# A change to a kernel

A Trainium2 kernel in raw Bass. Each change is traced through the code before it is run; then its result is given, and at the end why.

## The inputs

From the reference program:

~~~python
D_MODEL = 1024
BATCH = 1
SEQ = 1024
DEPTH = 2
DEC_BATCH = 8
DEC_SEQ = 4
PAST_LEN = 256
PAGE_SIZE = 128
N_A_LAYERS = DEPTH // 2
N_B_LAYERS = DEPTH - N_A_LAYERS
D_RNN = D_MODEL
N_LRU_BLOCKS = 8
LRU_BLOCK = D_RNN // N_LRU_BLOCKS
LRU_C = 8.0
CONV_A_WIDTH = 4
N_HEADS = 16
HEAD_DIM = D_MODEL // N_HEADS
D_FF = 3 * D_MODEL
CONV_F_WIDTH = 3
Q_BLOCK = 128
FORGET_BIAS_OFFSET = 3.0
RMS_EPS = 1e-6
kernel_name = "yoco_hawk_fox_convffn_step"
~~~

The reference program's inputs, by name, type and shape:

~~~text
x_prompt: float32 [1, 1024, 1024]
x_sample: float32 [8, 4, 1024]
cache_k: float32 [20, 128, 16, 64]
cache_v: float32 [20, 128, 16, 64]
cache_logf: float32 [20, 128, 16]
state_lru_h: float32 [1, 8, 1024]
state_lru_conv: float32 [1, 8, 3, 1024]
state_ffn_conv: float32 [2, 8, 2, 3072]
page_table: int32 [8, 2]
norm_a_g: float32 [1, 1024]
w_a_in: float32 [1, 1024, 2048]
conv_a_w: float32 [1, 4, 1024]
conv_a_b: float32 [1, 1024]
w_a_gate: float32 [1, 8, 128, 256]
b_a_gate: float32 [1, 8, 256]
lru_lambda: float32 [1, 1024]
w_a_out: float32 [1, 1024, 1024]
norm_f_g: float32 [2, 1024]
w_f_in: float32 [2, 1024, 6144]
conv_f_w: float32 [2, 3, 3072]
conv_f_b: float32 [2, 3072]
w_f_out: float32 [2, 3072, 1024]
norm_kv_g: float32 [1024]
w_kv: float32 [1024, 2064]
b_forget: float32 [16]
norm_b_g: float32 [1, 1024]
w_q: float32 [1, 1024, 1024]
w_o: float32 [1, 1024, 1024]
norm_out_g: float32 [1024]
~~~

## The kernel

This version passes the check below. Parts that the changes do not touch are left out, as marked.

~~~python
from contextlib import ExitStack
import numpy as np
import concourse.bass as bass
from concourse import mybir
F32 = mybir.dt.float32
F32R = mybir.dt.float32r
BF16 = mybir.dt.bfloat16
I32 = mybir.dt.int32
ALU = mybir.AluOpType
ACT = mybir.ActivationFunctionType
P = 128
D = 1024
KT = D // P
# ... lines 14 to 62 left out
def hybrid_step_kernel(nc, ins, outs):
    ctx = ExitStack()
    with ctx:
# ... lines 66 to 287 left out
        def load_weights(sp, src, first, per=0, step=0):
# ... lines 289 to 297 left out
        def hi_weights(act, first, per=0, step=0):
            first, per, step = fixed(first, per, step)
            if first >= J_END:
                return
            J, par, (n, gained) = first + per * step, first % 2, shape_of(first)
            if gained:
                act.wait_ge(w_gained, J - J_FG + 1)
            else:
                act.wait_ge(raw_ld[par], 16 * (first // 2 + 1 + per // 2 * step))
            wait(act, job_done, J - 1)
            if first == J_FG:
                nc.scalar.activation(gate_rows(0), gate_raw(), ACT.Copy).then_inc(w_hi, 1)
                return
            nc.scalar.activation(WH[:, par, 0:n], WR[:, par, 0:n], ACT.Copy).then_inc(w_hi, 1)
        def lo_weights(dve, first, per=0, step=0):
            first, per, step = fixed(first, per, step)
            if first >= J_END:
                return
            J, par, (n, _) = first + per * step, first % 2, shape_of(first)
            dve.wait_ge(w_hi, J + 1)
            if first == J_FG:
                nc.vector.tensor_tensor(gate_rows(GLO), gate_raw(), gate_rows(0).bitcast(F32),
                                        ALU.subtract).then_inc(w_ready, 1)
                return
            nc.vector.tensor_tensor(WL[:, par, 0:n], WR[:, par, 0:n], WH[:, par, 0:n].bitcast(F32),
                                    ALU.subtract).then_inc(w_ready, 1)
# ... lines 324 to 332 left out
        def job(pe, first, per, step, xh, xl, nk=KT, before_k=None, after_k=None, m=P, freed=None):
# ... lines 334 to 336 left out
            for k in range(nk):
# ... lines 338 to 342 left out
                elif freed is not None:
# ... lines 344 to 348 left out
        def split_hi(act, p, d, ready, value, gain=None, split=True):
# ... lines 350 to 352 left out
            elif split:
# ... lines 354 to 410 left out
        def _(sp):
# ... lines 412 to 501 left out
            def pair(c, t):
# ... lines 503 to 539 left out
                elif not last:
# ... lines 541 to 562 left out
            sp.wait_ge(lf_out, 16)
        @block.gpsimd
        def _(pool):
            nc.gpsimd.memset(rcol[:, :], 1.0).then_inc(a_pad, 1)
            nc.gpsimd.memset(RB[:, :, 0:WA - 1], 0.0).then_inc(a_pad, 1)
            nc.gpsimd.memset(aS[:, :, :, 0:1], 0.0).then_inc(a_pad, 1)
            pool.wait_ge(const_ld, 64)
            def conv_rows(n):
                wait(pool, xc_done, 2 * (n - 1))
                nc.gpsimd.tensor_copy(windows(RB[:, n % 2, :], WA - 1 + SEQ, DS + WA - 1)[:, :, 0:WA - 1],
                                      cst[:, n, :, :]).then_inc(a_win, 1)
            conv_rows(0)
            conv_rows(1)
            for n in range(KT):
                pool.wait_ge(acc_read, rec_job(n) + 1)
                nc.gpsimd.tensor_copy(cop[:, n, :], RB[:, n % 2, SEQ:SEQ + WA - 1]).then_inc(a_rows, 1)
                nc.gpsimd.tensor_copy(cos[:, n, :, :],
                                      windows(RB[:, n % 2, :], WA - 1 + SEQ, DS + WA - 1)[:, :, DS:]
                                      ).then_inc(a_rows, 1)
                if n + 2 < KT:
                    conv_rows(n + 2)
            sum_squares(pool, 1)
            pool.wait_ge(job_done, J_F0)
            nc.gpsimd.memset(GB[:, 0:WF - 1], 0.0).then_inc(f_pad, 1)
            def gain(first, per=0, t=0):
                par, (n, _) = first % 2, shape_of(first)
                w = WR[:, par, 0:n].rearrange("p (k m) -> p k m", k=KT)
                g = gains[:, 3 if first >= J_QKV and (first - J_QKV) % 3 == 0 else 2, :]
                pool.wait_ge(raw_ld[par], 16 * (first // 2 + 1 + per // 2 * t))
                nc.gpsimd.tensor_tensor(w, w, g.unsqueeze(2).to_broadcast([P, KT, n // KT]),
                                        ALU.mult).then_inc(w_gained, 1)
            for d in range(1, KT):
                if d >= KT - 2:
                    gain(J_FG + d - (KT - 2))
                add_square(pool, 2, d)
            gain(J_QKV + 1)
            nc.gpsimd.memset(ON16[:, :], 1.0).then_inc(fg_one, 1)
            pool.wait_ge(b_const, 16 * B_CONSTS)
            pool.wait_ge(ones_ld, 48)
            nc.gpsimd.tensor_copy(identB[:, :], ident[:, :]).then_inc(mask_ready, 1)
            nc.gpsimd.tensor_copy(maskB[:, :], maskF[:, :]).then_inc(mask_ready, 1)
            gain(J_QKV + 2)
            gain(J_QKV + 3)
            def pair(c, t):
                if c == 0:
                    pool.wait_ge(df_mm, 1)
                else:
                    wait_apart(pool, pv_done, PVS * c - 1 + 2 * PVS * t, zero_seen)
                for g in range(NPG):
                    nc.gpsimd.memset(PTX[g], 0.0).then_inc(ptx_zero, 1)
                for r in (4, 5, 6):
                    if J_QKV + 3 * c + r < J_O:
                        gain(J_QKV + 3 * c + r, 6, t)
            over_pairs(pair)
            sum_squares(pool, 3)
            pool.wait_ge(job_done, J_F1)
            nc.gpsimd.memset(GB[:, 0:WF - 1], 0.0).then_inc(f_pad, 1)
        @block.scalar
        def _(act):
            act.wait_ge(a_pad, 1)
            nc.scalar.activation(rcol[:, 9:10], rcol[:, 10:11], ACT.Sqrt).then_inc(root_ready, 1)
            act.wait_ge(gain_ld, 16)
            for d in range(KT):
                act.wait_ge(x_ld[d], 16)
                nc.scalar.activation(YH[:, d, :], X[:, d, :], ACT.Identity,
                                     scale=gains[:, 0, d:d + 1]).then_inc(x_hi, 1)
                nc.scalar.activation(SQ[d], X[:, d, :], ACT.Square).then_inc(sq_done, 1)
                if d < 2:
                    hi_weights(act, d)
            act.wait_ge(gw_ld, 16)
            nc.scalar.activation(GWH[:, :, :], GWR[:, :, :], ACT.Copy).then_inc(gw_hi, 1)
            act.wait_ge(ones_ld, 48)
            for func, n in ((ACT.Exp, 1), (ACT.Ln, 2)):
                act.wait_ge(lam_step, n)
                nc.scalar.activation(clam[:, :, 0], clam[:, :, 0], func,
                                     bias=(0.0 if func == ACT.Exp else cvec[:, 1:2])).then_inc(lam_step, 1)
            nc.scalar.activation(rcol[:, 11:12], rcol[:, 10:11], ACT.Sqrt).then_inc(root_ready, 1)
            act.wait_ge(col_done, 1)
# ... lines 641 to 646 stand in the diff
                act.wait_ge(xc_done, 2 * (n + 1))
                wait(act, gate_mm, 3 * n)
                nc.scalar.activation(XCH[:, :], XC[:, n % 2, 0:T], ACT.Copy).then_inc(xc_hi, 1)
            def gate_sigmoids(n, between=None):
                if n >= 2:
                    act.wait_ge(scan_done, n - 1)
                for c in range(3):
                    if between and c:
                        between(c)
                    act.wait_ge(gate_mm, 3 * n + c + 1)
                    for bank, out, bias in ((6, GR, 5), (7, GI, 6)):
                        nc.scalar.activation(out[:, n % 2, c * CH:(c + 1) * CH], psum[:, bank, 0:CH],
                                             ACT.Sigmoid, bias=apar[:, n, bias:bias + 1]).then_inc(gate_rd, 1)
            def gate_tanh(n):
                act.wait_ge(gate_rd, 6 * (n + 1))
                act.wait_ge(lam_step, 5)
                nc.scalar.activation(TM[:, n % 2, :], GR[:, n % 2, :], ACT.Tanh,
                                     scale=clam[:, n, 1:2]).then_inc(tanh_done, 1)
            def gate_exp(n):
                nc.scalar.activation(GR[:, n % 2, :], GR[:, n % 2, :], ACT.Exp,
                                     scale=clam[:, n, 0:1]).then_inc(a0_done, 1)
            def coefficients(n, weights=None):
                act.wait_ge(mm2_done, n + 1)
                nc.scalar.activation(GR[:, n % 2, :], GR[:, n % 2, :], ACT.Sqrt,
                                     scale=-1.0).then_inc(root_done, 1)
                if weights is not None:
                    hi_weights(act, weights)
                nc.scalar.activation(TM[:, n % 2, 0:SEQ], TM[:, n % 2, 0:SEQ], ACT.Identity,
                                     bias=cvec[:, 1:2], scale=-1.0).then_inc(a_done, 1)
                nc.scalar.activation(aS[:, n, :, 1:], TM[:, n % 2, SEQ:T].rearrange("p (b r) -> p b r", r=DS),
                                     ACT.Identity, bias=cvec[:, 1:2], scale=-1.0).then_inc(a_done, 1)
            def branch(n):
                act.wait_ge(acc_read, branch_job(n) + 1)
                nc.scalar.activation(U[:, n % 2, :], U[:, n % 2, :], ACT.Gelu_apprx_tanh).then_inc(br_gelu, 1)
                if 0 < n < KT - 1:
                    nc.scalar.activation(rcol[:, 11:12], rcol[:, 10:11], ACT.Sigmoid)
            def y_split_hi(n):
                if n < KT - 1:
                    act.wait_ge(x_free, n + 1)
                else:
# ... lines 687 to 693 stand in the diff
            conv_hi(1)
            gate_tanh(0)
            gate_exp(0)
            hi_weights(act, branch_job(0) + 2)
            gate_sigmoids(1)
            hi_weights(act, rec_job(2) + 2)
            coefficients(0)
            branch(0)
            for n in range(1, KT - 1):
                if n > 1:
                    gate_sigmoids(n)
                gate_tanh(n)
                if n > 1:
                    hi_weights(act, rec_job(n + 1) + 2)
                gate_exp(n)
                conv_hi(n + 1)
                coefficients(n, branch_job(n) + 2)
                branch(n)
            for n in range(2):
                y_split_hi(n)
            gate_sigmoids(KT - 1, lambda c: y_split_hi(c + 1))
            y_split_hi(4)
            gate_tanh(KT - 1)
            gate_exp(KT - 1)
            y_split_hi(5)
            y_split_hi(6)
            hi_weights(act, J_AOUT + 1)
            coefficients(KT - 1)
            branch(KT - 1)
            y_split_hi(KT - 1)
            act.wait_ge(a_rows, 2 * KT)
            for d in range(KT):
                hi_weights(act, J_AOUT + d + 2)
                split_hi(act, 1, d, acc_read, J_AOUT + d + 1, gain=1)
            root(act, 1)
            def conv_rows(f):
                nc.scalar.activation(windows(GB[:, :], WF - 1 + SEQ, DS + WF - 1)[:, :, 0:WF - 1],
                                     fst[:, f, :, :], ACT.Copy).then_inc(f_win, 1)
            def ffn(L, step, last):
                first = (J_F0, J_F1)[L]
                act.wait_ge(f_par, 32 * (L * FSTEPS + step + 1))
                conv_rows(0)
                for j in range(FJ):
                    f = j // 2
                    F = L * FSTEPS * FT + f + FT * step
                    hi_weights(act, first + j + 2, FJ, step)
                    if j < 2 * FT and j % 2 == 0:
                        act.wait_ge(f_c3, 2 * F + 2)
                        nc.scalar.activation(CB[:, f % 2, 0:T], CB[:, f % 2, 0:T],
                                             ACT.Gelu_apprx_tanh).then_inc(f_gelu, 1)
                        if f == 0:
                            wait(act, f_out, 32 * (L * FSTEPS + step))
                        nc.scalar.activation(fop[:, f, :], GB[:, SEQ:SEQ + WF - 1], ACT.Copy).then_inc(f_rows, 1)
                        nc.scalar.activation(fos[:, f, :, :],
                                             windows(GB[:, :], WF - 1 + SEQ, DS + WF - 1)[:, :, DS:],
                                             ACT.Copy).then_inc(f_rows, 1)
                        if f + 1 < FT:
                            conv_rows(f + 1)
                    elif j < 2 * FT:
                        act.wait_ge(h_done, F + 1)
                        nc.scalar.activation(FYH[:, f, :], U[:, f % 2, :], ACT.Copy).then_inc(h_hi, 1)
                    elif last and j < FJ - 1 + (L == 0):
                        d = j - 2 * FT
                        if L == 1 and d == 0:
                            nc.scalar.activation(rcol[:, 12:13], rcol[:, 10:11], ACT.Sqrt).then_inc(y_root, 1)
                        split_hi(act, 2 + 2 * L, d, acc_read, first + j + 1 + FJ * step, split=(L == 0))
            def ffn_layer(L):
                act.wait_ge(job_done, (J_F0, J_F1)[L])
                ffn(L, 0, False)
                for step in range(1, FSTEPS - 1):
                    ffn(L, step, False)
                ffn(L, FSTEPS - 1, True)
            ffn_layer(0)
            root(act, 2)
            hi_weights(act, J_FG + 2)
            act.wait_ge(fg_step, 2)
            nc.scalar.activation(VS[0:NH, :], VS[0:NH, :], ACT.Exp).then_inc(fg_act, 1)
            act.wait_ge(fg_act, 1)
            nc.scalar.activation(VS[0:NH, :], VS[0:NH, :], ACT.Ln, bias=cvec[0:NH, 1:2]).then_inc(fg_act, 1)
            hi_weights(act, J_FG + 3)
            hi_weights(act, J_FG + 4)
# ... lines 775 to 793 left out
            def pair(c, t):
# ... lines 795 to 800 left out
                for v in range(UNITS + 3):
# ... lines 802 to 813 left out
                    if c == NHP - 1 and v == UNITS + 1:
# ... lines 815 to 817 left out
                        hi_weights(act, J_LATE + 1)
# ... lines 819 to 846 left out
                    elif 2 <= v <= UNITS:
# ... lines 848 to 861 left out
                    if v in HI_SLOTS and c < NHP - 1:
                        hi_weights(act, *jq(4 + HI_SLOTS.index(v)))
                    if c == NHP - 1 and v == 1:
                        o_split_hi(HK - 1)
                    if c == NHP - 1 and v in LAST_HI:
                        hi_weights(act, J_O + 1 + LAST_HI.index(v))
# ... lines 868 to 871 left out
            def o_split_hi(d):
                nc.scalar.activation(yo(d, 0), X[:, d, :], ACT.Copy).then_inc(o_hi, 1)
            act.wait_ge(x_out, 16 * KT)
            over_pairs(pair)
            act.wait_ge(pv_done, PVS * NHP)
            act.wait_ge(v_out, 16 * NHP)
            act.wait_ge(o_half, PVS * NHP)
            act.wait_ge(o_read, NQB * NHP)
            o_split_hi(KT - 1)
            for d in range(KT):
                hi_weights(act, J_LATE + d + 2)
                split_hi(act, 3, d, acc_read, J_LATE + d + 1, gain=4)
            root(act, 3)
            ffn_layer(1)
            def y_sqrt(c):
                act.wait_ge(y_col, c + 1)
                full = 3 if c < 2 else 2
                col = 3 * c
                bank = psum[:, 6 + c % 2, :]
                nc.scalar.activation(rcol[:, col:col + full], bank[:, col:col + full], ACT.Sqrt,
                                     bias=cvec[:, 0:1]).then_inc(y_root, 1)
                if full < 3:
                    nc.scalar.activation(rcol[0:NS, 8:9], bank[0:NS, 8:9], ACT.Sqrt,
                                         bias=cvec[0:NS, 0:1]).then_inc(y_root, 1)
            for c, (a, b) in enumerate(YCHUNKS):
                act.wait_ge(y_evicted, c + 1)
                act.wait_ge(sq_sum, 7 * 3 + 5)
                nc.scalar.activation(U[:, 1, a:b], X[:, KT - 1, a:b], ACT.Square).then_inc(y_squared, 1)
                if c == 1:
                    y_sqrt(0)
                    y_sqrt(1)
            y_sqrt(2)
        @block.tensor
        def _(pe):
            def stream_ready(p):
                return lambda k: pe.wait_ge(x_lo, KT * p + k + 1)
            def gate_chunk(n, c):
                if c == 0:
                    pe.wait_ge(xc_lo, n + 1)
                    if n == 0:
                        pe.wait_ge(gw_lo, 1)
                        pe.wait_ge(rs_act, 1)
                        pe.wait_ge(rs_dve, 2)
                wait(pe, gate_rd, 2 * (3 * n + c))
                cols = slice(c * CH, (c + 1) * CH)
                for g in range(2):
                    wh, wl = GWH[:, n, g * P:(g + 1) * P], GWL[:, n, g * P:(g + 1) * P]
                    nc.tensor.matmul(psum[:, 6 + g, 0:CH], wh, XCH[:, cols], start=True, stop=False)
                    nc.tensor.matmul(psum[:, 6 + g, 0:CH], wh, XCL[:, cols], start=False, stop=False)
                    mm = nc.tensor.matmul(psum[:, 6 + g, 0:CH], wl, XCH[:, cols], start=False, stop=True)
                mm.then_inc(gate_mm, 1)
            for k in range(KT - 1):
                pe.wait_ge(x_lo, k + 1)
                for J in range(2):
                    if k == 0:
                        pe.wait_ge(w_ready, J + 1)
                    if J == 0 or k < KT - 2:
                        k_step(k, J, J, YH, YL, KT)
            pe.wait_ge(x_lo, KT)
            k_step(KT - 1, 0, 0, YH, YL, KT).then_inc(job_done, 1)
            pe.wait_ge(ones_ld, 48)
            pe.wait_ge(sq_acc, KT - 1)
            for i in range(9):
                m = min(P, T - P * i)
                mm = nc.tensor.matmul(psum[0:m, 6, i:i + 1], SQ[0][:, P * i:P * i + m], ones[:, 0:1],
                                      start=(i == 0), stop=(i == 8), skip_group_check=True)
            mm.then_inc(col_done, 1)
            k_step(KT - 2, 1, 1, YH, YL, KT)
            pe.wait_ge(rc_ready, 1)
            for i in range(8):
                mm = nc.tensor.transpose(psum[:, 7 - i // 4, P * (i % 4):P * (i % 4 + 1)],
                                         rcol[:, i:i + 1].to_broadcast([P, P]), ident[:, :])
                if i % 4 == 3:
                    mm.then_inc(rs_t, 1)
            nc.tensor.transpose(psum[:, 2, CH:CH + NS], rcol[0:NS, 8:9].to_broadcast([NS, P]),
                                ident[0:NS, 0:NS]).then_inc(rs_t, 1)
            k_step(KT - 1, 1, 1, YH, YL, KT).then_inc(job_done, 1)
            for J in range(2, J_AOUT):
# ... lines 950 to 956 stand in the diff
            for J in (J_AOUT, J_AOUT + 1):
                pe.wait_ge(w_ready, J + 1)
                pe.wait_ge(acc_read, J - 1)
# ... lines 960 to 966 stand in the diff
            k_step(KT - 1, (J_AOUT + 1) % 2, (J_AOUT + 1) % 2, YH, YL, KT).then_inc(job_done, 1)
            for J in range(J_AOUT + 2, J_F0):
                job(pe, J, 0, 0, YH, YL)
            def ffn(L, step, head=False, tail=False):
                first = (J_F0, J_F1)[L]
                for j in range(2 * FT):
                    job(pe, first + j, FJ, step, XH, XL,
                        before_k=stream_ready(1 + 2 * L) if head and j == 0 else None)
                    if head and j == 0:
                        mean_square(pe, 1 + 2 * L)
                for d in range(KT - (L == 1 and tail)):
                    hidden = (lambda k: pe.wait_ge(h_lo, L * FSTEPS * FT + k + 1 + FT * step)) if d == 0 else None
                    job(pe, first + 2 * FT + d, FJ, step, FYH, FYL, nk=FT, before_k=hidden)
            def ffn_layer(L):
                ffn(L, 0, head=True)
                for step in range(1, FSTEPS - 1):
                    ffn(L, step)
                ffn(L, FSTEPS - 1, tail=True)
            ffn_layer(0)
            pe.wait_ge(w_ready, J_FG + 1)
            pe.wait_ge(acc_read, J_FG - 1)
            for k in range(KT):
                stream_ready(2)(k)
                w = WH[:, J_FG % 2, k * (GLO + NH):(k + 1) * (GLO + NH)]
                for y, part in ((XH, 0), (XL, 1)):
                    for ch in range(3):
                        mm = nc.tensor.matmul(psum[0:GLO + NH, ch, 0:CH], w, y[:, k, ch * CH:(ch + 1) * CH],
                                              start=(k == 0 and part == 0), stop=(k == KT - 1 and part == 1),
                                              skip_group_check=True)
            mm.then_inc(job_done, 1)
            mean_square(pe, 2)
            job(pe, J_QKV, 0, 0, XH, XL)
            job(pe, J_QKV + 1, 0, 0, XH, XL)
            pe.wait_ge(lf_ready, 1)
            pe.wait_ge(sqrt_done, 6)
            nc.tensor.transpose(psum[0:NS, 7, 0:NH], VS[0:NH, SEQ:T], ident[0:NH, 0:NH]).then_inc(lnt, 1)
            def decay_rows(k):
                if k != KT - 2:
                    return
                pe.wait_ge(acc_read, J_QKV + 2)
                pe.wait_ge(b_const, 16 * B_CONSTS)
                pe.wait_ge(lnx, 1)
                nc.tensor.matmul(S_ps[:, 0:DK], LP[:, 0, :, :].rearrange("p b h -> p (b h)"), C0[:, :],
                                 start=True, stop=False, skip_group_check=True)
                nc.tensor.matmul(S_ps[:, 0:DK], LP[:, 1, :, :].rearrange("p b h -> p (b h)"), C1[:, :],
                                 start=False, stop=False, skip_group_check=True)
                nc.tensor.matmul(S_ps[:, 0:DK], LNX[:, :, :].rearrange("p b h -> p (b h)"), CN[:, :],
                                 start=False, stop=True, skip_group_check=True).then_inc(df_mm, 1)
            job(pe, J_QKV + 2, 0, 0, XH, XL, before_k=decay_rows)
            def pair(c, t):
                u0, last = UNITS * c + 2 * UNITS * t, c == NHP - 1
                steps = [(n, k) for n in range(3 * EARLY if last else len(CHUNKS)) for k in range(HK if last else KT)]
                def bank_free(n):
                    if n < 2:
                        pe.wait_ge(acc_read, J_QKV + 3 * (c + 1) + 6 * t)
                    elif n % 3 == 1:
                        pe.wait_ge(acc_read, J_QKV + 3 * (c + 1) + n // 3 + 6 * t)
                    else:
                        pe.wait_ge(qkv_rd, 6 * c + 2 * ((n - 2) // 3) + (n - 2) % 3 + 1 + 12 * t)
                def project():
                    n, k = steps.pop(0)
                    r, ch = (n // 3, n % 3) if last else CHUNKS[n]
                    nk = HK if last else KT
                    first = J_QKV + 3 * (c + 1) + r
                    if n % 3 == 0 and k == 0:
                        pe.wait_ge(w_ready, first + 1 + 6 * t)
                    if k == 0:
                        bank_free(n)
                    wh = WH[:, first % 2, k * P:(k + 1) * P]
                    wl = WL[:, first % 2, k * P:(k + 1) * P]
                    if last and n == 0:
                        pe.wait_ge(o_lo, k + 1)
                    yh, yl = (yo(k, 0), yo(k, 1)) if last else (XH[:, k, :], XL[:, k, :])
                    for w, y, part in ((wh, yh, 0), (wh, yl, 1), (wl, yh, 2)):
                        mm = nc.tensor.matmul(A_ps[(c + n) % 2], w, y[:, ch * CH:(ch + 1) * CH],
                                              start=(k == 0 and part == 0), stop=(k == nk - 1 and part == 2),
                                              skip_group_check=True)
                    if k == nk - 1:
# ... lines 1045 to 1128 left out
                def product(d):
# ... lines 1130 to 1134 left out
                    elif c or d:
# ... lines 1136 to 1147 left out
                for v in range(UNITS + 2):
# ... lines 1149 to 1156 left out
                    elif v >= 4 and v % 2 == 0:
# ... lines 1158 to 1171 left out
                                              skip_group_check=True)
                if k == KT - 1:
                    mm.then_inc(job_done, 1)
            over_pairs(pair)
            pe.wait_ge(w_ready, J_LATE + 1)
            pe.wait_ge(s_read, UNITS * NHP)
            for k in range(KT - 1):
                o_step(0, k, (0, 1))
            pe.wait_ge(o_read, NQB * NHP)
            for k in range(KT - 1):
                o_step(0, k, (2,))
            o_step(0, KT - 1, (0, 1, 2))
            for d in range(1, KT):
                pe.wait_ge(w_ready, J_LATE + d + 1)
                pe.wait_ge(acc_read, J_LATE + d - 1)
                for k in range(0 if d < KT - EARLY else HK, KT):
                    o_step(d, k, (0, 1, 2))
            ffn_layer(1)
            J, par = J_END - 1, (J_END - 1) % 2
            def y_columns(c):
                pe.wait_ge(y_summed, c + 1)
                a, b = YCHUNKS[c]
                tiles = range(a // P, (b + P - 1) // P)
                for i in tiles:
                    m = min(P, b - P * i)
                    mm = nc.tensor.matmul(psum[0:m, 6 + c % 2, i:i + 1], RS[:, P * i:P * i + m], ones[:, 0:1],
                                          start=(i == tiles[0]), stop=(i == tiles[-1]), skip_group_check=True)
                mm.then_inc(y_col, 1)
            def y_spread(c):
                pe.wait_ge(y_rcol, c + 1)
                a, b = YCHUNKS[c]
                for i in range(a // P, (b + P - 1) // P):
                    m = min(P, b - P * i)
                    mm = nc.tensor.transpose(psum[:, 3 * (1 - par) + c, P * i - a:P * i - a + m],
                                             rcol[0:m, i:i + 1].to_broadcast([m, P]), ident[0:m, 0:m])
                mm.then_inc(y_rs, 1)
            pe.wait_ge(w_ready, J + 1)
            pe.wait_ge(acc_read, J - 1)
            for c, (a, b) in enumerate(YCHUNKS):
                for k in range(FT):
                    wh, wl = WH[:, par, k * P:(k + 1) * P], WL[:, par, k * P:(k + 1) * P]
                    for w, h, part in ((wh, FYH, 0), (wh, FYL, 1), (wl, FYH, 2)):
                        mm = nc.tensor.matmul(psum[:, 3 * par + c, 0:b - a], w, h[:, k, a:b],
                                              start=(k == 0 and part == 0), stop=(k == FT - 1 and part == 2),
                                              skip_group_check=True)
                    if k == FT - 1:
                        mm.then_inc(y_mm, 1)
                    if c == 2 and k == 1:
                        y_spread(0)
                    if c > 0 and k == FT - 2:
                        y_columns(c - 1)
            y_spread(1)
            y_columns(2)
            y_spread(2)
        @block.vector
        def _(dve):
            for d in range(KT):
                dve.wait_ge(x_hi, d + 1)
                nc.vector.scalar_tensor_tensor(YL[:, d, :], X[:, d, :], gains[:, 0, d:d + 1],
                                               YH[:, d, :].bitcast(F32), ALU.mult, ALU.subtract).then_inc(x_lo, 1)
                if d < 2:
                    lo_weights(dve, d)
                if d > 0:
                    dve.wait_ge(sq_done, d + 1)
                    wait(dve, sq_acc, d - 1)
                    nc.vector.tensor_tensor(SQ[0], SQ[0], SQ[d], ALU.add).then_inc(sq_acc, 1)
                if d == KT - 2:
                    dve.wait_ge(const_ld, 64)
                    nc.vector.scalar_tensor_tensor(clam[:, :, 0], apar[:, :, 7], -1.0, apar[:, :, 7],
                                                   ALU.mult, ALU.min).then_inc(lam_step, 1)
            dve.wait_ge(gw_hi, 1)
            nc.vector.tensor_tensor(GWL[:, :, :], GWR[:, :, :], GWH[:, :, :].bitcast(F32),
                                    ALU.subtract).then_inc(gw_lo, 1)
            dve.wait_ge(lam_step, 3)
            nc.vector.scalar_tensor_tensor(clam[:, :, 1], apar[:, :, 7], 0.0, clam[:, :, 0],
                                           ALU.min, ALU.subtract).then_inc(lam_step, 1)
            dve.wait_ge(lam_step, 4)
            nc.vector.tensor_scalar(clam[:, :, 0], clam[:, :, 1], 8.0, None, ALU.mult)
# ... lines 1250 to 1255 stand in the diff
            nc.vector.tensor_copy(RS[:, SEQ:T], psum[:, 2, CH:CH + NS]).then_inc(rs_dve, 1)
            dve.wait_ge(rs_act, 1)
            dve.wait_ge(rs_dve, 2)
            def rec_in(n):
                J, b = rec_job(n), n % 2
                dve.wait_ge(job_done, J + 1)
# ... lines 1262 to 1268 stand in the diff
                    dve.wait_ge(a_pad, 3)
                    dve.wait_ge(gw_lo, 1)
                if n >= 2:
                    dve.wait_ge(ix_done, n - 1)
                dve.wait_ge(a_win, n + 1)
                dve.wait_ge(acc_read, rec_job(n) + 1)
                nc.vector.tensor_scalar(XC[:, b, 0:CW], RB[:, b, 3:RW], apar[:, n, 3:4], apar[:, n, 4:5],
                                        ALU.mult, ALU.add).then_inc(a_conv, 1)
                for s in (2, 1):
                    dve.wait_ge(a_conv, 3 * n + 3 - s)
                    nc.vector.scalar_tensor_tensor(XC[:, b, 0:CW], RB[:, b, s:s + CW], apar[:, n, s:s + 1],
                                                   XC[:, b, 0:CW], ALU.mult, ALU.add).then_inc(a_conv, 1)
                dve.wait_ge(a_conv, 3 * n + 3)
                nc.vector.scalar_tensor_tensor(XC[:, b, 0:SEQ], RB[:, b, 0:SEQ], apar[:, n, 0:1],
                                               XC[:, b, 0:SEQ], ALU.mult, ALU.add).then_inc(xc_done, 1)
                nc.vector.scalar_tensor_tensor(
                    XC[:, b, SEQ:T].rearrange("p (b r) -> p b r", r=DS),
                    windows(RB[:, b, :], SEQ + 3, DS + 3)[:, :, 0:DS], apar[:, n, 0:1],
                    windows(XC[:, b, :], SEQ + 3, DS + 3)[:, :, 0:DS],
                    ALU.mult, ALU.add).then_inc(xc_done, 1)
            def conv_lo(n):
                dve.wait_ge(xc_hi, n + 1)
                nc.vector.tensor_tensor(XCL[:, :], XC[:, n % 2, 0:T], XCH[:, :].bitcast(F32),
                                        ALU.subtract).then_inc(xc_lo, 1)
            def complement(n):
                dve.wait_ge(tanh_done, n + 1)
                dve.wait_ge(a0_done, n + 1)
                nc.vector.scalar_tensor_tensor(TM[:, n % 2, :], GR[:, n % 2, :], 1.0, TM[:, n % 2, :],
                                               ALU.add, ALU.mult).then_inc(m_done, 1)
            def minus_square(n):
                dve.wait_ge(m_done, n + 1)
                nc.vector.scalar_tensor_tensor(GR[:, n % 2, :], TM[:, n % 2, :], 2.0, TM[:, n % 2, :],
                                               ALU.subtract, ALU.mult).then_inc(mm2_done, 1)
            def i_times_xc(n):
                dve.wait_ge(gate_rd, 6 * (n + 1))
                nc.vector.tensor_tensor(GI[:, n % 2, :], GI[:, n % 2, :], XC[:, n % 2, 0:T],
                                        ALU.mult).then_inc(ix_done, 1)
            def branch_scaled(n):
                J = branch_job(n)
                dve.wait_ge(job_done, J + 1)
                scaled(dve, J % 2, U[:, n % 2, :]).then_inc(acc_read, 1)
            def branch_in(n):
                branch_scaled(n)
                lo_weights(dve, branch_job(n) + 2)
            def state(n):
                b = n % 2
                dve.wait_ge(root_done, n + 1)
                dve.wait_ge(ix_done, n + 1)
                nc.vector.tensor_tensor(GI[:, b, 0:SEQ], GI[:, b, 0:SEQ], GR[:, b, 0:SEQ], ALU.mult).then_inc(b_done, 1)
                nc.vector.tensor_tensor(bS[:, n, :, 1:], GI[:, b, SEQ:T].rearrange("p (b r) -> p b r", r=DS),
                                        GR[:, b, SEQ:T].rearrange("p (b r) -> p b r", r=DS), ALU.mult).then_inc(b_done, 1)
                dve.wait_ge(a_done, 2 * (n + 1))
                dve.wait_ge(b_done, 2 * (n + 1))
                nc.vector.tensor_tensor_scan(X[:, n, 0:SEQ], TM[:, b, 0:SEQ], GI[:, b, 0:SEQ], 0.0,
                                             ALU.mult, ALU.add).then_inc(scan_done, 1)
                own = [t[:, n, :, :].rearrange("p b r -> p (b r)") for t in (bS, aS)]
                nc.vector.tensor_tensor_scan(own[0], own[1], own[0], 0.0, ALU.mult, ALU.add).then_inc(hs_done, 1)
                dve.wait_ge(scan_done, n + 1)
                nc.vector.tensor_copy(hl[:, n, 0:1], X[:, n, SEQ - 1:SEQ]).then_inc(h_dec, 1)
                dve.wait_ge(hs_done, n + 1)
                nc.vector.tensor_copy(hl[:, n, 1:], bS[:, n, :, DS]).then_inc(h_dec, 1)
            def branch_y(n):
                b = n % 2
                dve.wait_ge(br_gelu, n + 1)
                dve.wait_ge(h_dec, 2 * (n + 1))
                nc.vector.tensor_tensor(X[:, n, 0:SEQ], U[:, b, 0:SEQ], X[:, n, 0:SEQ], ALU.mult).then_inc(y_done, 1)
                nc.vector.tensor_tensor(X[:, n, SEQ:T].rearrange("p (b r) -> p b r", r=DS),
                                        U[:, b, SEQ:T].rearrange("p (b r) -> p b r", r=DS),
                                        bS[:, n, :, 1:], ALU.mult).then_inc(y_done, 1)
            def y_split_lo(n):
                dve.wait_ge(y_hi, n + 1)
                nc.vector.tensor_tensor(YL[:, n, :], X[:, n, :], YH[:, n, :].bitcast(F32),
                                        ALU.subtract).then_inc(y_lo, 1)
            rec_in(0)
            conv(0)
            rec_in(1)
            conv_lo(0)
            conv(1)
            conv_lo(1)
            complement(0)
            minus_square(0)
            i_times_xc(0)
            branch_in(0)
            rec_in(2)
            conv(2)
            state(0)
            branch_y(0)
            for n in range(1, KT - 1):
                if n > 1:
                    rec_in(n + 1)
                    conv(n + 1)
                complement(n)
                minus_square(n)
                conv_lo(n + 1)
                i_times_xc(n)
                branch_in(n)
                state(n)
                branch_y(n)
            for n in range(5):
                y_split_lo(n)
# ... lines 1369 to 1376 stand in the diff
            branch_y(KT - 1)
            y_split_lo(KT - 1)
            for d in range(KT):
                J = J_AOUT + d
                dve.wait_ge(job_done, J + 1)
                dve.wait_ge(x_ld[d], 32)
                nc.vector.tensor_tensor(thirds(X[:, d, :]), acc(J % 2), thirds(X[:, d, :]),
                                        ALU.add).then_inc(acc_read, 1)
                lo_weights(dve, J + 2)
                split_lo(dve, 1, d, gain=1)
            inverse(dve, 1)
            def ffn(L, step, last):
                first = (J_F0, J_F1)[L]
                def y_add(d):
                    dve.wait_ge(sq_done, KT * 4 + d + 1)
                    if d >= 2:
                        dve.wait_ge(sq_sum, 7 * 3 + d - 1)
                    nc.vector.tensor_tensor(RS[:, :], RS[:, :], square_to(d), ALU.add).then_inc(sq_sum, 1)
                def hidden_lo(f):
                    dve.wait_ge(h_hi, L * FSTEPS * FT + f + 1 + FT * step)
                    nc.vector.tensor_tensor(FYL[:, f, :], U[:, f % 2, :], FYH[:, f, :].bitcast(F32),
                                            ALU.subtract).then_inc(h_lo, 1)
                for j in range(FJ - (last and L == 1)):
                    J, slot, f = first + j + FJ * step, (first + j) % 2, j // 2
                    F = L * FSTEPS * FT + f + FT * step
                    dve.wait_ge(job_done, J + 1)
                    if j < 2 * FT and j % 2 == 0:
                        wait(dve, f_rows, 2 * F)
                        scaled_in(dve, slot, GB, WF - 1, DS + WF - 1).then_inc(acc_read, 1)
                        if f > 0:
                            hidden_lo(f - 1)
                        lo_weights(dve, first + j + 2, FJ, step)
                        c = f % 2
                        dve.wait_ge(f_pad, L + 1)
                        dve.wait_ge(f_win, F + 1)
                        dve.wait_ge(acc_read, J + 1)
                        nc.vector.tensor_scalar(CB[:, c, 0:FW], GB[:, 2:GW], fpar[:, f, 2:3], fpar[:, f, 3:4],
                                                ALU.mult, ALU.add).then_inc(f_c1, 1)
                        dve.wait_ge(f_c1, F + 1)
                        nc.vector.scalar_tensor_tensor(CB[:, c, 0:FW], GB[:, 1:1 + FW], fpar[:, f, 1:2],
                                                       CB[:, c, 0:FW], ALU.mult, ALU.add).then_inc(f_c2, 1)
                        dve.wait_ge(f_c2, F + 1)
                        nc.vector.scalar_tensor_tensor(CB[:, c, 0:SEQ], GB[:, 0:SEQ], fpar[:, f, 0:1],
                                                       CB[:, c, 0:SEQ], ALU.mult, ALU.add).then_inc(f_c3, 1)
                        nc.vector.scalar_tensor_tensor(
                            CB[:, c, SEQ:T].rearrange("p (b r) -> p b r", r=DS),
                            windows(GB[:, :], SEQ + 2, DS + 2)[:, :, 0:DS], fpar[:, f, 0:1],
                            windows(CB[:, c, :], SEQ + 2, DS + 2)[:, :, 0:DS],
                            ALU.mult, ALU.add).then_inc(f_c3, 1)
                    elif j < 2 * FT:
                        wait(dve, h_lo, F - 1)
                        scaled(dve, slot, U[:, f % 2, :]).then_inc(acc_read, 1)
                        lo_weights(dve, first + j + 2, FJ, step)
                        dve.wait_ge(f_gelu, F + 1)
                        dve.wait_ge(acc_read, J + 1)
                        nc.vector.tensor_tensor(U[:, f % 2, :], U[:, f % 2, :], CB[:, f % 2, 0:T],
                                                ALU.mult).then_inc(h_done, 1)
                        if f == FT - 1:
                            hidden_lo(f)
                    else:
                        d = j - 2 * FT
                        nc.vector.tensor_tensor(thirds(X[:, d, :]), acc(slot), thirds(X[:, d, :]),
                                                ALU.add).then_inc(acc_read, 1)
                        lo_weights(dve, first + j + 2, FJ, step)
                        if last and L == 0:
                            split_lo(dve, 2, d)
                        if last and L == 1 and d > 1:
                            y_add(d - 1)
                if last and L == 1:
                    y_add(KT - 2)
            def ffn_layer(L):
                ffn(L, 0, False)
                for step in range(1, FSTEPS - 1):
                    ffn(L, step, False)
                ffn(L, FSTEPS - 1, True)
            ffn_layer(0)
            inverse(dve, 2)
            lo_weights(dve, J_FG + 2)
# ... lines 1455 to 1475 left out
            lo_weights(dve, J_FG + 3)
# ... lines 1477 to 1481 left out
            lo_weights(dve, J_FG + 4)
# ... lines 1483 to 1531 left out
            def pair(c, t):
# ... lines 1533 to 1563 left out
                def inserted_last(v):
# ... lines 1565 to 1570 left out
                    if v in LAST_LO:
                        lo_weights(dve, J_O + LAST_LO[v])
# ... lines 1573 to 1578 left out
                def inserted(v):
# ... lines 1580 to 1583 left out
                    if v in LO_SLOTS:
                        lo_weights(dve, J_QKV + 3 * c + 4 + LO_SLOTS.index(v), 6, t)
# ... lines 1586 to 1646 left out
            lo_weights(dve, J_LATE + 1)
            for d in range(KT):
# ... lines 1649 to 1653 left out
                lo_weights(dve, J_LATE + d + 2)
# ... lines 1655 to 1700 left out
    first = np.where(t[:, None] <= keys[None, :], -1.0 / SCALE, 0.0)
# ... lines 1702 to 1800 left out
~~~

## The check

Each version is built for the chip and then run in the instruction-level simulator with its race detector on. The run must end, and the outputs must be finite and agree with the reference within bounds. A version can fail by a data race, a semaphore race, a deadlock, NaN or inf, wrong values, a read of memory that it has not written, or a refusal by the build. The simulator fills memory that was never written with NaN and refuses most reads of bytes that still belong to an earlier tile.

## Change 1, to the kernel above

~~~diff
--- before.py
+++ after.py
@@ -641,6 +641,7 @@
             nc.scalar.activation(rcol[:, 0:8], psum[:, 6, 0:8], ACT.Sqrt, bias=cvec[:, 0:1]).then_inc(root_ready, 1)
             nc.scalar.activation(rcol[0:NS, 8:9], psum[0:NS, 6, 8:9], ACT.Sqrt,
                                  bias=cvec[0:NS, 0:1]).then_inc(root_ready, 1)
+            hi_weights(act, 2)
             act.wait_ge(rs_t, 2)
             nc.scalar.activation(RS[:, 512:SEQ], psum[:, 6, :], ACT.Copy).then_inc(rs_act, 1)
             def conv_hi(n):
@@ -687,7 +688,6 @@
                     act.wait_ge(job_done, J_AOUT)
                 act.wait_ge(y_done, 2 * (n + 1))
                 nc.scalar.activation(YH[:, n, :], X[:, n, :], ACT.Copy).then_inc(y_hi, 1)
-            hi_weights(act, 2)
             hi_weights(act, 3)
             conv_hi(0)
             gate_sigmoids(0)
@@ -950,7 +950,7 @@
                 n = J // 2 - 1 if J == 2 else (J - 1) // 2
                 last = J == J_AOUT - 1
                 def between(k):
-                    first = 5 if J in (2, 5) else 4
+                    first = 6 if J == 2 else 5 if J == 5 else 4
                     if (J == 2 or J % 2) and first <= k < first + 3:
                         gate_chunk(n, k - first)
                 job(pe, J, 0, 0, YH, YL, after_k=between, freed=x_free if last else None)
@@ -960,7 +960,7 @@
                 for k in range(KT - 1):
                     if J == J_AOUT:
                         pe.wait_ge(y_lo, k + 1)
-                    elif k == KT // 2:
+                    elif k == KT // 2 + 1:
                         pe.wait_ge(y_lo, KT)
                         k_step(KT - 1, J_AOUT % 2, J_AOUT % 2, YH, YL, KT).then_inc(job_done, 1)
                     k_step(k, J % 2, J % 2, YH, YL, KT)
@@ -1250,6 +1250,7 @@
             nc.vector.tensor_scalar(clam[:, :, 1], clam[:, :, 1], -4.0, None, ALU.mult).then_inc(lam_step, 1)
             dve.wait_ge(root_ready, 4)
             nc.vector.reciprocal(rcol[:, 0:9], rcol[:, 0:9]).then_inc(rc_ready, 1)
+            lo_weights(dve, 2)
             dve.wait_ge(rs_t, 1)
             nc.vector.tensor_copy(RS[:, 0:512], psum[:, 7, :]).then_inc(rs_dve, 1)
             dve.wait_ge(rs_t, 3)
@@ -1262,7 +1263,8 @@
                 if n >= 2:
                     dve.wait_ge(a_rows, 2 * (n - 1))
                 scaled_in(dve, J % 2, RB[:, b, :], WA - 1, DS + WA - 1).then_inc(acc_read, 1)
-                lo_weights(dve, J + 2)
+                if n > 0:
+                    lo_weights(dve, J + 2)
             def conv(n):
                 b = n % 2
                 if n == 0:
@@ -1369,8 +1371,8 @@
             i_times_xc(KT - 1)
             branch_scaled(KT - 1)
             complement(KT - 1)
+            y_split_lo(5)
             minus_square(KT - 1)
-            y_split_lo(5)
             y_split_lo(6)
             lo_weights(dve, J_AOUT + 1)
             state(KT - 1)
~~~

### Trace

1. Hunks in order.
 - ACT: `hi_weights(act, 2)` now sits before `act.wait_ge(rs_t, 2)`. It touches WR/WH slot 0, `raw_ld[0]`, `job_done` and `w_hi`.
 - ACT: the old call before `hi_weights(act, 3)` goes.
 - PE: in `between`, `first` becomes 6 for J = 2, stays 5 for J = 5 and 4 otherwise. It touches banks 6 and 7 and `gate_mm`.
 - PE: the late last step of job J_AOUT moves from k = 4 to k = 5 of job J_AOUT + 1.
 - DVE: `lo_weights(dve, 2)` moves ahead of `dve.wait_ge(rs_t, 1)`. It touches WL slot 0 and `w_ready`.
 - DVE: `rec_in(0)` loses its `lo_weights`.
 - DVE: `y_split_lo(5)` now precedes `minus_square(KT - 1)`.

2. ACT's early conversion. Is WH slot 0 free? `wait(act, job_done, J - 1)` asks for 1, given by `k_step(KT - 1, 0, 0, YH, YL, KT).then_inc(job_done, 1)`. PE issues that before the column sums, and `act.wait_ge(col_done, 1)` has already passed. The load wait is `raw_ld[0]` >= 32. The SP lines that issue that load are left out. `w_hi` still counts 0, 1, 2, 3 in order, so J = 2 raises it to 3.

3. DVE's early subtraction. It waits `w_hi` >= 3. ACT reaches that after its four `root_ready` increments and needs neither `rc_ready` nor `rs_t`, so no cycle arises between the two engines here. The write of WL slot 0 is ordered behind job 0 through `w_hi`. `w_ready` runs 0, 1, 2 and then 3 from `rec_in(1)`, since rec_job(0) = 0 and rec_job(1) = 1. No weight is split twice or skipped.

4. `w_ready` = 3 can now arrive before `RS[:, SEQ:T]` is copied out of bank 2. Can job 2 (banks 0 to 2) overwrite it? The waits inside `job` are left out. The written-out jobs pair `w_ready, J + 1` with `acc_read, J - 1`; for J = 2 that would be `acc_read` >= 1, which follows `dve.wait_ge(rs_dve, 2)` on DVE. Nothing printed shows a fault, though the hidden wait cannot be confirmed. Gate banks 6 and 7 carry their own `rs_act` and `rs_dve` waits.

5. PE's `between`, by hand. `job(pe, J, 0, 0, YH, YL, after_k=between, ...)` leaves `nk=KT`, which is 8, and the body is `for k in range(nk)`, so k runs 0 to 7.
 - Before, J = 2: first = 5; k = 5, 6, 7 give chunks 0, 1, 2.
 - After, J = 2: first = 6; the condition is 6 <= k < 9. k = 6 gives chunk 0, k = 7 gives chunk 1, and chunk 2 would need k = 8.
 - J = 3: first = 4, n = 1, chunks 0, 1, 2 at k = 4, 5, 6. J = 5: k = 5, 6, 7, n = 2. J = 15: k = 4, 5, 6, n = 7. These are complete.
 Does some other call supply `gate_chunk(0, 2)`? The only printed caller is `between`, and n = 0 occurs only for J = 2. Part of the body of `job` is left out, but its printed loop never yields 8.

6. Consequence. Each `gate_chunk` increments `gate_mm` once, so J = 2 leaves it at 2. ACT in `gate_sigmoids(0)` does c = 0 (wait 1), c = 1 (wait 2), then c = 2: `act.wait_ge(gate_mm, 3 * n + c + 1)` = 3. `gate_rd` stands at 4.
 PE goes on to J = 3 and at k = 4 calls `gate_chunk(1, 0)`, where `wait(pe, gate_rd, 2 * (3 * n + c))` asks for 6. ACT supplies the fifth and sixth increments only after `gate_mm` = 3, and PE supplies that only past this wait. DVE later stops in `complement(0)`, since `gate_tanh(0)` never runs. Chunk (1, 0) also asks `xc_lo` >= 2, which needs `conv_hi(1)` on ACT, after the blocked sigmoids. Both waits close the same cycle.

7. Remaining places. In the J_AOUT + 1 loop, k runs 0 to 6, so k = 5 is reached, `y_lo` >= 8 is awaited and job J_AOUT finishes once; the final step then finishes J_AOUT + 1. `y_split_lo(5)` waits `y_hi` >= 6; ACT issues that before `coefficients(KT - 1)` needs `mm2_done`, so the swap adds no cycle. Its operands X, YH and YL are apart from the TM and GR of `minus_square`.

8. Weighing. The moved weight splits keep their counts, with hidden load and job waits as residual doubt. The lost third gate chunk of block 0 is certain on every schedule from the printed loop, and it stops ACT and PE early, before any output could be compared. Forecast: a deadlock at `gate_mm` >= 3 on ACT against `gate_rd` >= 6 on PE.

Verdict before the run: it deadlocks (chance of passing: 11 in 100).

### Result

The version deadlocked.

~~~text
DeadlockException: Deadlock detected!
simulate(): machine quiescent with 20 timeline(s) still parked — deadlock:
  core 0 I-165: parked on SemWait { wait: SyncWait { sync_type: semaphore, id: 116, ant_name: Some("w_ready"), wait_mode: sem_ge_imm, wait_value: Some(5), wait_reg: None }, receive_overhead_ns: 0 }
  core 0 I-1904: parked on SemWait { wait: SyncWait { sync_type: semaphore, id: 118, ant_name: Some("acc_read"), wait_mode: sem_ge_imm, wait_value: Some(4), wait_reg: None }, receive_overhead_ns: 35 }
  core 0 I-2133: parked on SemWait { wait: SyncWait { sync_type: semaphore, id: 136, ant_name: Some("gate_mm"), wait_mode: sem_ge_imm, wait_value: Some(3), wait_reg: None }, receive_overhead_ns: 8 }
[cut]
~~~

## Trying a fix

Steps 5 and 6 found this: the parked `gate_mm` wait for 3 is ACT's in `gate_sigmoids(0)`, and chunk (0, 2) is never issued. The message is cut before any `gate_rd` line. The repair issues that chunk at k = 7 and keeps the later start.

~~~diff
--- before.py
+++ after.py
@@ -954,4 +954,6 @@
                     if (J == 2 or J % 2) and first <= k < first + 3:
                         gate_chunk(n, k - first)
+                        if J == 2 and k == KT - 1:
+                            gate_chunk(n, 2)
                 job(pe, J, 0, 0, YH, YL, after_k=between, freed=x_free if last else None)
             for J in (J_AOUT, J_AOUT + 1):
~~~

Job 2 now issues chunk 0 at k = 6 and chunks 1 and 2 at k = 7, so `gate_mm` reaches 3. Chunk 2 waits `gate_rd` >= 4, which ACT supplies after chunk 1 without needing any later PE work, as before the change. `gate_mm` returns to three per block. The remaining risk is a race that the early deadlock hid, in the earlier weight splits or at J_AOUT; the printed waits show none. Chance of passing: 91 in 100.

The patched version passed the check.

The run passes, so `gate_chunk(0, 2)` at k = 7 cures the fault on the simulator; the patched version was not run on a chip. Chunk 0 stays at k = 6. What is given up is the k step of job 2 that stood between chunks 1 and 2.

## Why change 1 failed

The rule comes from the code: a semaphore wait needs increments that the program really issues, and a hook called from a loop issues only what its indices reach. Before the change, `first = 5 if J in (2, 5) else 4` gave k = 5, 6, 7 for J = 2, the last window that fits in eight steps. A chip would wait too, since the missing matmuls are absent from the program (not run).

The trace in hindsight. The forecast was right, by the real cause; step 5 decided it. Step 6 is false in "DVE later stops in `complement(0)`": DVE stops earlier, in `conv_lo(1)`, at `xc_hi` >= 2, because `conv_hi(1)` follows the blocked sigmoids on ACT. Step 8 is false in "against `gate_rd` >= 6 on PE": `pe.wait_ge(xc_lo, n + 1)` stands before that wait in `gate_chunk(1, 0)`, and `xc_lo` stays at 1, so PE does not reach the `gate_rd` wait.

Steps 2 and 4 left doubts about hidden load and job waits. The patched version keeps both moved splits of weights 2, the shifted last step of J_AOUT and the `y_split_lo(5)` swap, so the simulator accepts them together.

To carry over. When work inserted by a loop hook is shifted to a later index, check that the last index of its window is still below the trip count, and count the increments against the consumer's last wait.
